# A change to a kernel

A Trainium2 kernel in raw Bass. Each change is traced through the code before it is run; then its result is given, and at the end why.

## The inputs

From the reference program:

~~~python
D_MODEL = 2048
BATCH = 1
SEQ = 256
DEPTH = 1
CHUNK = 64
Q_BLOCK = 128
HEAD_DIM = 128
SB_HEADS = 8
DN_HEADS = 8
SB_WIDTH = SB_HEADS * HEAD_DIM
DN_WIDTH = DN_HEADS * HEAD_DIM
MIX_WIDTH = SB_WIDTH + DN_WIDTH
SHORT_CONV = 4
FFN_CONV = 3
D_FF = 5632
IN_COLS = 3 * SB_WIDTH + 4 * DN_WIDTH + 2 * DN_HEADS
EPS = 1e-6
kernel_name = "sb_gdn_hybrid_convffn_block"
_drawn_inputs = setup_inputs
def setup_inputs(seed: int = 0) -> dict:
    key = jax.random.key(seed)
    ks = jax.random.split(key, 20)
    f32 = jnp.float32
    nrm = lambda k, shape, s: jax.random.normal(k, shape, f32) * s
    gain = lambda k, shape: 1.0 + 0.05 * jax.random.normal(k, shape, f32)
    dt = jnp.exp(jax.random.uniform(ks[5], (DEPTH, DN_HEADS), f32, math.log(1e-3), math.log(1e-1)))
    return {
        "x": jax.random.normal(ks[0], (BATCH, SEQ, D_MODEL), f32),
        "w_in": nrm(ks[1], (DEPTH, D_MODEL, IN_COLS), D_MODEL ** -0.5),
        "sb_out_gain": gain(ks[2], (DEPTH, HEAD_DIM)),
        "dn_conv_w": nrm(ks[3], (DEPTH, SHORT_CONV, 3 * DN_WIDTH), SHORT_CONV ** -0.5),
        "dn_a_log": jnp.log(jax.random.uniform(ks[4], (DEPTH, DN_HEADS), f32, 1.0, 16.0)),
        "dn_dt_bias": dt + jnp.log(-jnp.expm1(-dt)),
        "dn_out_gain": gain(ks[6], (DEPTH, HEAD_DIM)),
        "w_out": nrm(ks[7], (DEPTH, MIX_WIDTH, D_MODEL), MIX_WIDTH ** -0.5),
        "ln_mix_pre": gain(ks[8], (DEPTH, D_MODEL)),
        "ln_mix_post": gain(ks[9], (DEPTH, D_MODEL)),
        "w_up": nrm(ks[10], (DEPTH, D_MODEL, 2 * D_FF), D_MODEL ** -0.5),
        "ffn_conv_w": nrm(ks[11], (DEPTH, FFN_CONV, 2 * D_FF), FFN_CONV ** -0.5),
        "ffn_conv_b": nrm(ks[12], (DEPTH, 2 * D_FF), 0.01),
        "w_down": nrm(ks[13], (DEPTH, D_FF, D_MODEL), D_FF ** -0.5),
        "ln_ffn_pre": gain(ks[14], (DEPTH, D_MODEL)),
        "ln_ffn_post": gain(ks[15], (DEPTH, D_MODEL)),
    }
def setup_inputs(seed=0):
    import zlib
    import numpy as np
    out = dict(_drawn_inputs(seed))
    spreads = {}
    factors = {'dn_out_gain': 2.669, 'ffn_conv_b': 7.09}
    for name, (base, spread) in spreads.items():
        noise = np.random.default_rng([zlib.crc32(name.encode()), seed]).standard_normal(out[name].shape)
        drawn = base * np.exp(spread * noise) if base else spread * noise
        out[name] = __import__('jax').numpy.asarray(drawn.astype(out[name].dtype))
    for name, factor in factors.items():
        out[name] = (out[name] * factor).astype(out[name].dtype)
    return out
~~~

## The kernel

This version passes the check below. Parts that the changes do not touch are left out, as marked.

~~~python
from contextlib import ExitStack
import numpy as np
import concourse.bass as bass
from concourse import mybir
P = 128
T = 256
D = 2048
KT = D // P
DFF = 5632
FT = DFF // P
HEADS = 8
NJ = T // P
EPS = 1e-6
QSCALE = float(P) ** -0.5
GROUP = 4
CHUNK_K = 4
CHUNK = 2048
RAW = 4
DN_GROUPS = 6
IN_GROUPS = 14
OUT_GROUPS = 4
UP_STEPS = FT // GROUP
IN_CHUNKS = IN_GROUPS * 4
OUT_CHUNKS = OUT_GROUPS * 4
UP_CHUNKS = UP_STEPS * 8
DOWN_K = 2
DOWN_TILES = 8
HALF_CHUNKS = FT // DOWN_K
DOWN_CHUNKS = 2 * HALF_CHUNKS
CHUNKS = IN_CHUNKS + OUT_CHUNKS + UP_CHUNKS + DOWN_CHUNKS
LEVELS = 7
UNITS = HEADS * NJ
def hybrid_block_kernel(nc, x, wts, w_ba, norm_gains, head_gains, dn_conv, dn_gate, ffn_cw, ffn_cb, out):
    f32 = mybir.dt.float32
    f32r = mybir.dt.float32r
    ALU = mybir.AluOpType
    ACT = mybir.ActivationFunctionType
    ctx = ExitStack()
    with ctx:
        def sb(name, shape, dt=f32):
            return ctx.enter_context(nc.sbuf_tensor(name, shape, dt))
        def sem(name):
            return ctx.enter_context(nc.semaphore(name))
        res = sb("residual", [P, KT, T])
        raw = sb("raw", [P, RAW, CHUNK])
        w_hi = sb("w_hi", [P, 2, CHUNK], f32r)
        w_lo = sb("w_lo", [P, 2, CHUNK], f32r)
        half = sb("half", [P, 2, T])
        ident = sb("ident", [P, P])
        ones = sb("ones", [P, P])
        gains = sb("gains", [P, 4, KT])
        hgains = sb("hgains", [P, 2])
        dcw = sb("dcw", [P, 4, 24])
        fcw = sb("fcw", [P, 3, 2 * FT])
        fcb = sb("fcb", [P, 2 * FT])
        rstd = sb("rstd", [P, T])
        vrow = sb("vrow", [P, T])
        ssum = sb("ssum", [P, T])
        base = (nc.sbuf_base + 63) // 64 * 64
        xhl = nc.alloc_sbuf_tensor_at("xhl", [P, KT, 2, T], f32r, offset=base)
        down = nc.alloc_sbuf_tensor_at("down", [P, KT, T], f32, offset=base)
        dsq = nc.alloc_sbuf_tensor_at("dsq", [P, 2, T], f32, offset=base + KT * T * 4)
        base += KT * 2 * T * 4
        room = (nc.sbuf_usable_end - base) // 4
        arena = nc.alloc_sbuf_tensor_at("arena", [P, room], f32, offset=base)
        act = nc.alloc_sbuf_tensor_at("ffn_act", [P, FT, 2, T], f32r, offset=base)
        used = [0]
        def cut(n):
            a = used[0]
            used[0] += n
            assert used[0] <= room, (used[0], room)
            return arena[:, a:a + n]
        proj = cut(56 * T).rearrange("p (n t) -> p n t", t=T)
        tmat = cut(UNITS * P).rearrange("p (u n) -> p u n", n=P)
# ... lines 75 to 89 left out
        hist = arena[:, c0:c0 + 2 * (T + 3)].rearrange("p (b t) -> p b t", b=2)
        conv = arena[:, c0 + 1024:c0 + 1024 + 2 * T].rearrange("p (b t) -> p b t", b=2)
        mixo = arena[:, 0:KT * T].rearrange("p (n t) -> p n t", t=T)
        f0 = FT * 2 * T
        fhist = arena[:, f0:f0 + 4 * (T + 2)].rearrange("p (b t) -> p b t", b=4)
        f1 = f0 + 4 * (T + 2)
        fconv = arena[:, f1:f1 + 4 * T].rearrange("p (b t) -> p b t", b=4)
        gelu = arena[:, f1 + 4 * T:f1 + 8 * T].rearrange("p (b t) -> p b t", b=4)
        prod = arena[:, f1 + 8 * T:f1 + 10 * T].rearrange("p (b t) -> p b t", b=2)
        assert f1 + 10 * T <= room, (f1 + 10 * T, room)
        wba = arena[:, c0 + 2048:c0 + 2048 + 256].rearrange("p (k n) -> p k n", n=16)
        small = arena[0:8, c0 + 2304:c0 + 2304 + 6 * T].rearrange("p (r t) -> p r t", t=T)
        gate = sb("gate", [8, 8])
        cols = sb("cols", [P, 6, HEADS])
        ps = [ctx.enter_context(nc.psum_tensor(f"bank{i}", [P, 512], f32)) for i in range(8)]
        raw_full = [sem(f"raw_full{i}") for i in range(RAW)]
        hi_ready = sem("hi_ready")
        lo_ready = sem("lo_ready")
        chunk_used = sem("chunk_used")
        bank_full = sem("bank_full")
        half_ready = sem("half_ready")
        bank_free = sem("bank_free")
        small_in = sem("small_in")
        x_in = sem("x_in")
        const_ready = sem("const_ready")
        out_done = sem("out_done")
        T_ = dict()
        def s(name):
            if name not in T_:
                T_[name] = sem(name)
            return T_[name]
        sums = [0]
        def square_sum(pool, step, src, k, buf, slot):
            if k == 0:
# ... lines 124 to 126 left out
                sums[0] += 1
            else:
                step(pool.tensor_tensor(buf[:, slot, :], src[:, k, :], src[:, k, :], ALU.mult))
                ins = pool.tensor_tensor(ssum[:, :], ssum[:, :], buf[:, slot, :], ALU.add)
            if k == KT - 1:
                ins.then_inc(s("ss_ready"), 1)
            else:
                step(ins)
        spb = arena[:, a0:a0 + 8 * 512].rearrange("p (b n) -> p b n", n=512)
        AB = [spb[:, i, 0:384] for i in (0, 1)]
        SP = [spb[:, i, 0:384] for i in (2, 3)]
        AT = [spb[:, i, 0:384] for i in (4, 5)]
        VT = [spb[:, i, 0:256] for i in (6, 7)]
        osb = arena[:, a0 + 8192:a0 + 8192 + 1024].rearrange("p (b n) -> p b n", n=256)
        def l2b(i):
            return ltri[:, 4 * (i % 2):4 * (i % 2) + 4, :].rearrange("p u n -> p (u n)")
        def eg(h):
            return tmat[:, h, :]
        def neg_w(b):
            return tmat[:, 0:4, :].rearrange("p u n -> p (u n)") if b == 0 else \
                tmat[:, 8:12, :].rearrange("p u n -> p (u n)")
        def state(b):
            return tmat[:, 4:8, :].rearrange("p u n -> p (u n)") if b == 0 else \
                tmat[:, 12:16, :].rearrange("p u n -> p (u n)")
        def v_new(b, j):
            o = 8 * b + 4 * j
            return ltri[:, o:o + 4, :].rearrange("p u n -> p (u n)")
        def l2_apply(dve, i):
            dve.wait_ge(s("l2_rstd"), i + 1)
            nc.vector.tensor_tensor(proj[:, 2 * i:2 * i + 2, :], proj[:, 2 * i:2 * i + 2, :],
                                    l2b(i).rearrange("p (a t) -> p a t", t=T), ALU.mult).then_inc(s("l2_done"), 1)
        def head_norm_inv(dve, h, name, bank):
            dve.wait_ge(s(f"{name}_mm"), h + 1)
            b = osb[:, 2 + h % 2, :]
            nc.vector.tensor_scalar(b, ps[bank + h % 2][:, 0:T] if name == "on" else ps[4 + h % 2][:, 0:T],
                                    1.0 / P, EPS, ALU.mult, ALU.add).then_inc(s(f"{name}_v"), 1)
            dve.wait_ge(s(f"{name}_v"), h + 1)
            nc.vector.reciprocal(b, b).then_inc(s(f"{name}_inv"), 1)
        def dn_gate_out(dve, h):
            V = nc.vector
            dve.wait_ge(s("on_rstd"), h + 1)
            V.scalar_tensor_tensor(proj[:, h, :], proj[:, h, :], hgains[:, 1:2], osb[:, 2 + h % 2, :],
                                   ALU.mult, ALU.mult).then_inc(s("mixd_n"), 1)
            dve.wait_ge(s("mixd_n"), h + 1)
            V.tensor_tensor(proj[:, h, :], proj[:, h, :], proj[:, 24 + h, :], ALU.mult).then_inc(s("mixd_f"), 1)
            dve.wait_ge(s("mixd_hi"), h + 1)
            V.tensor_tensor(xhl[:, HEADS + h, 1, :], proj[:, h, :], xhl[:, HEADS + h, 0, :].bitcast(f32), ALU.subtract
                            ).then_inc(s("mix_lo"), 1)
        def sb_out(dve, h):
            V = nc.vector
            dve.wait_ge(s("son_rstd"), h + 1)
            V.scalar_tensor_tensor(proj[:, 32 + h, :], proj[:, 32 + h, :], hgains[:, 0:1], osb[:, 2 + h % 2, :],
                                   ALU.mult, ALU.mult).then_inc(s("mixs_f"), 1)
            dve.wait_ge(s("mixs_hi"), h + 1)
            V.tensor_tensor(xhl[:, h, 1, :], proj[:, 32 + h, :], xhl[:, h, 0, :].bitcast(f32), ALU.subtract
                            ).then_inc(s("mix_lo"), 1)
        def norm_mm(pe, h):
            pe.wait_ge(s("o_sq"), h + 1)
            if h >= 2:
                pe.wait_ge(s("on_v"), h - 1)
            nc.tensor.matmul(ps[6 + h % 2][:, 0:T], ones[:, :], osb[:, h % 2, :], start=True, stop=True
                             ).then_inc(s("on_mm"), 1)
        block = ctx.enter_context(nc.Block())
        x_v = x
        NX = 4
# ... lines 192 to 207 left out
        def _(pool):
            n = [0]
            def step(ins):
                n[0] += 1
                ins.then_inc(s("pool_step"), 1)
                pool.wait_ge(s("pool_step"), n[0])
# ... lines 214 to 219 left out
            pool.affine_select(out=sel[:, :, :], in_=sel[:, :, :], compare_op=ALU.is_equal, fill=0.0, base=0,
                               pattern=[[-1, HEADS], [0, P]], channel_multiplier=1).then_inc(s("sel_ready"), 1)
            for lv in range(LEVELS):
                w = 1 << lv
# ... lines 224 to 233 left out
            for k in range(KT):
                pool.wait_ge(s("xn_hi"), k + 1)
                pool.tensor_tensor(xhl[:, k, 1, :], full[:, k, :], xhl[:, k, 0, :].bitcast(f32), ALU.subtract
                                   ).then_inc(s("xn_lo"), 1)
            pool.wait_ge(s("proj_done"), 1)
            for i in range(8):
                pool.tensor_tensor(squ[:, 2 * i:2 * i + 2, :], proj[:, 2 * i:2 * i + 2, :], proj[:, 2 * i:2 * i + 2, :],
# ... lines 241 to 246 left out
            for h in range(HEADS):
                pool.tensor_scalar(proj[:, 32 + h, :], proj[:, 32 + h, :], QSCALE, 0.0, ALU.mult, ALU.add
                                   ).then_inc(s("sbq"), 1)
            pool.wait_ge(s("dn_done"), 1)
            step(pool.memset(xb[:, 0, 0, :], -1.0))
            pool.memset(xb[:, 0, 1, :], -1.0).then_inc(s("tri_ready"), 1)
# ... lines 253 to 267 left out
            for k in range(KT):
                pool.wait_ge(s("mixo_tile"), k + 1)
                square_sum(pool, step, mixo, k, squ[:, 0:2, :], k % 2)
            for k in range(KT):
# ... lines 272 to 278 left out
            pool.memset(fhist[:, :, 0:2], 0.0).then_inc(s("fhist_ready"), 1)
            with pool.Fori(0, UP_STEPS) as i:
                for q in range(GROUP):
                    pool.wait_ge(s("act_hi"), i * 4 + (q + 1))
                    pool.tensor_tensor(act[:, bass.ds(i * 4 + q, 1), 1, :].rearrange("p a t -> p (a t)"),
                                       prod[:, q % 2, :],
                                       act[:, bass.ds(i * 4 + q, 1), 0, :].rearrange("p a t -> p (a t)").bitcast(f32),
                                       ALU.subtract).then_inc(s("act_lo"), 1)
            for k in range(KT):
                pool.wait_ge(s("down_tile"), k + 1)
                square_sum(pool, step, down, k, dsq, k % 2)
        @block.scalar
        def _(act_e):
            def split(c, q, slot):
                act_e.wait_ge(raw_full[slot], q * 16 + 16)
                act_e.wait_ge(chunk_used, c + 1)
                nc.scalar.activation(w_hi[:, slot % 2, :], raw[:, slot, :], ACT.Copy).then_inc(hi_ready, 1)
            def halves(n, j, b, full, full_count):
                act_e.wait_ge(full, full_count)
                act_e.wait_ge(bank_free, n - 1 + 4)
                nc.scalar.activation(half[:, j % 2, :], ps[b][:, T:2 * T], ACT.Copy).then_inc(half_ready, 1)
            def group_halves(g, j):
                if j < GROUP - 1:
                    halves(g * 4 + j, j, j, bank_full, g * 3 + (j + 1))
                else:
                    halves(g * 4 + j, j, j, chunk_used, g * 4 + 6)
            def splits4(i, c0_, q0):
                for j in range(1, 5):
                    split(i * 4 + (c0_ + j), i + (q0 + j // 4), j % 4)
            act_e.dma_start(gains[:, :, :], norm_gains).then_inc(small_in, 16)
            act_e.dma_start(hgains[:, :], head_gains).then_inc(small_in, 16)
            act_e.dma_start(dcw[:, :, :], dn_conv).then_inc(small_in, 16)
            act_e.dma_start(gate[:, 0:2], dn_gate).then_inc(small_in, 16)
            act_e.dma_start(fcw[:, :, :], ffn_cw).then_inc(small_in, 16)
            act_e.dma_start(fcb[:, :], ffn_cb).then_inc(small_in, 16)
# ... lines 314 to 318 left out
            act_e.wait_ge(s("x_inv"), 1)
            nc.scalar.activation(rstd[:, :], vrow[:, :], ACT.Sqrt).then_inc(s("x_rstd"), 1)
            for k in range(KT):
                act_e.wait_ge(s("xn_f"), k + 1)
                nc.scalar.activation(xhl[:, k, 0, :], full[:, k, :], ACT.Copy).then_inc(s("xn_hi"), 1)
            act_e.wait_ge(raw_full[0], 16)
            nc.scalar.activation(w_hi[:, 0, :], raw[:, 0, :], ACT.Copy).then_inc(hi_ready, 1)
            with act_e.Fori(0, DN_GROUPS) as g:
                splits4(g, 0, 0)
                def silu(j):
                    act_e.wait_ge(s("conv_step"), g * 16 + (4 * j + 4))
                    nc.scalar.activation(proj[:, bass.ds(g * 4 + j, 1), :].rearrange("p a t -> p (a t)"),
                                         conv[:, j % 2, :], ACT.Silu).then_inc(s("silu_done"), 1)
                for j in range(GROUP):
                    group_halves(g, j)
# ... lines 334 to 342 left out
            def step(ins):
                n[0] += 1
                ins.then_inc(s("act_step"), 1)
                act_e.wait_ge(s("act_step"), n[0])
            act_e.wait_ge(s("proj_done"), 1)
            nc.scalar.activation(proj[:, 24:32, :], proj[:, 24:32, :], ACT.Silu).then_inc(s("z_done"), 1)
            nc.scalar.activation(small[:, 0, :], ps[4][0:8, 0:T], ACT.Exp, scale=-1.0).then_inc(s("eb"), 1)
            step(nc.scalar.activation(small[:, 1, :], ps[5][0:8, 0:T], ACT.Identity, bias=gate[:, 1:2]))
            step(nc.scalar.activation(small[:, 2, :], small[:, 1, :], ACT.Abs))
            step(nc.scalar.activation(small[:, 3, :], small[:, 2, :], ACT.Exp, scale=-1.0))
            nc.scalar.activation(gate[:, 2:3], gate[:, 0:1], ACT.Exp).then_inc(s("ga"), 1)
            nc.scalar.activation(small[:, 4, :], small[:, 3, :], ACT.Ln, bias=1.0).then_inc(s("ga"), 1)
            act_e.wait_ge(s("gc_ready"), 2)
# ... lines 356 to 374 left out
            for b in range(2):
                act_e.wait_ge(s("w_mm"), b + 1)
                nc.scalar.activation(neg_w(b), ps[5][:, :], ACT.Copy, scale=-1.0).then_inc(s("w_sb"), 1)
                act_e.wait_ge(s("s_mm"), b + 1)
                nc.scalar.activation(state(b), ps[6][:, :], ACT.Copy).then_inc(s("s_sb"), 1)
                for h in range(4 * b, 4 * b + 4):
                    act_e.wait_ge(s("o_mm"), h + 1)
                    nc.scalar.activation(proj[:, h, :], ps[4 + h % 2][:, 0:T], ACT.Copy).then_inc(s("o_sb"), 1)
                    if h >= 2:
                        act_e.wait_ge(s("on_mm"), h - 1)
                    nc.scalar.activation(osb[:, h % 2, :], ps[4 + h % 2][:, 0:T], ACT.Square).then_inc(s("o_sq"), 1)
                for h in range(4 * b, 4 * b + 4):
                    act_e.wait_ge(s("on_inv"), h + 1)
                    nc.scalar.activation(osb[:, 2 + h % 2, :], osb[:, 2 + h % 2, :], ACT.Sqrt).then_inc(s("on_rstd"), 1)
                    act_e.wait_ge(s("mixd_f"), h + 1)
                    nc.scalar.activation(xhl[:, HEADS + h, 0, :], proj[:, h, :], ACT.Copy).then_inc(s("mixd_hi"), 1)
            for h in range(HEADS + 1):
                if h < HEADS:
# ... lines 393 to 404 left out
            for h in range(HEADS + 1):
                if h < HEADS:
                    act_e.wait_ge(s("so_sb"), h + 1)
                    if h >= 2:
                        act_e.wait_ge(s("son_mm"), h - 1)
                    nc.scalar.activation(osb[:, h % 2, :], proj[:, 32 + h, :], ACT.Square).then_inc(s("so_sq"), 1)
                if h:
# ... lines 412 to 415 left out
                    act_e.wait_ge(s("mixs_f"), g + 1)
                    nc.scalar.activation(xhl[:, g, 0, :], proj[:, 32 + g, :], ACT.Copy).then_inc(s("mixs_hi"), 1)
            with act_e.Fori(IN_GROUPS, IN_GROUPS + OUT_GROUPS) as g:
                splits4(g, 0, 0)
                for j in range(GROUP):
                    group_halves(g, j)
            for stage, (inv, rs) in enumerate((("m_inv", "m_rstd"), ("h_inv", "h_rstd"))):
                act_e.wait_ge(s(inv), 1)
                nc.scalar.activation(rstd[:, :], vrow[:, :], ACT.Sqrt).then_inc(s(rs), 1)
            for k in range(KT):
                act_e.wait_ge(s("hn_f"), k + 1)
                nc.scalar.activation(xhl[:, k, 0, :], full[:, k, :], ACT.Copy).then_inc(s("hn_hi"), 1)
            UC = IN_CHUNKS + OUT_CHUNKS
            def gelu_tile(i, q):
                act_e.wait_ge(s("fconv_step"), i * 24 + (3 * q + 3))
                act_e.wait_ge(s("prod_ready"), i * 4 + (q + 1))
                nc.scalar.activation(gelu[:, q, :], fconv[:, q % 2, :], ACT.Gelu_apprx_tanh
                                     ).then_inc(s("gelu_done"), 1)
            def act_hi(i, q):
                act_e.wait_ge(s("prod_ready"), i * 4 + (q + 5))
                nc.scalar.activation(act[:, bass.ds(i * 4 + q, 1), 0, :].rearrange("p a t -> p (a t)"),
                                     prod[:, q % 2, :], ACT.Copy).then_inc(s("act_hi"), 1)
            def up_group(g, work):
                for q in range(GROUP):
                    split(g * 4 + (q + 1), g + (q + 1) // 4, (q + 1) % 4)
                    work(q)
                for q in range(GROUP):
                    group_halves(g, q)
            up_group(UC // 4, lambda q: None)
            with act_e.Fori(0, UP_STEPS - 1) as i:
                up_group(i * 2 + (UC // 4 + 1), lambda q: gelu_tile(i, q))
                up_group(i * 2 + (UC // 4 + 2), lambda q: act_hi(i, q))
            up_group(UC // 4 + 2 * UP_STEPS - 1, lambda q: gelu_tile(UP_STEPS - 1, q))
            DC = UC + UP_CHUNKS
            for hf in range(2):
                c = DC + hf * HALF_CHUNKS
                last = hf == 1
                n_here = HALF_CHUNKS - (1 if last else 0)
                k = 1
                while (c + k) % 4:
                    split(c + k, (c + k) // 4, (c + k) % 4)
                    if hf == 0:
                        act_hi(UP_STEPS - 1, k - 1)
                    k += 1
                if hf == 0:
                    act_hi(UP_STEPS - 1, GROUP - 1)
                turns = (n_here - k + 1) // 4
                with act_e.Fori(0, turns) as r:
                    for j in range(4):
                        split(r * 4 + (c + k + j), r + (c + k) // 4, j)
                for k in range(k + 4 * turns, n_here + 1):
                    split(c + k, (c + k) // 4, (c + k) % 4)
                for j in range(DOWN_TILES):
                    if j < DOWN_TILES - 1:
                        halves(DC + hf * DOWN_TILES + j, j, j, bank_full, DC // 4 * 3 + hf * (DOWN_TILES - 1) + j + 1)
                    else:
                        halves(DC + hf * DOWN_TILES + j, j, j, chunk_used, c + HALF_CHUNKS + 2)
            act_e.wait_ge(s("f_inv"), 1)
            nc.scalar.activation(rstd[:, :], vrow[:, :], ACT.Sqrt).then_inc(s("f_rstd"), 1)
        @block.vector
        def _(dve):
            V = nc.vector
            n = [0]
            def step(ins):
                n[0] += 1
                ins.then_inc(s("dve_step"), 1)
                dve.wait_ge(s("dve_step"), n[0])
            def split(c, slot):
                dve.wait_ge(hi_ready, c + 1)
                V.tensor_tensor(w_lo[:, slot % 2, :], raw[:, slot, :], w_hi[:, slot % 2, :].bitcast(f32), ALU.subtract
                                ).then_inc(lo_ready, 1)
            def added(n_, j, b, out_):
                dve.wait_ge(half_ready, n_ + 1)
                return V.tensor_tensor(out_, ps[b][:, 0:T], half[:, j % 2, :], ALU.add).then_inc(bank_free, 1)
            def splits4(i, c0_):
                for j in range(1, 5):
                    split(i * 4 + (c0_ + j), j % 4)
            V.memset(vrow[:, 0:1], 0.0).then_inc(bank_free, 4)
            V.memset(vrow[:, 1:2], 0.0).then_inc(chunk_used, 2)
            V.memset(vrow[:, 2:3], 0.0).then_inc(s("silu_done"), 2)
            dve.wait_ge(s("x_sq"), NX)
            V.tensor_reduce(ssum[:, :], proj[:, 0:KT, :].rearrange("p k t -> p t k"), mybir.AxisListType.X, ALU.add
                            ).then_inc(s("x_ss"), 1)
            dve.wait_ge(s("xsum_mm"), 1)
            step(V.tensor_scalar(vrow[:, :], ps[4][:, 0:T], 1.0 / D, EPS, ALU.mult, ALU.add))
            V.reciprocal(vrow[:, :], vrow[:, :]).then_inc(s("x_inv"), 1)
            dve.wait_ge(small_in, 16 * 7)
            dve.wait_ge(s("x_rstd"), 1)
            for k in range(KT):
                V.scalar_tensor_tensor(full[:, k, :], res[:, k, :], gains[:, 0, k:k + 1], rstd[:, :], ALU.mult, ALU.mult
                                       ).then_inc(s("xn_f"), 1)
            split(0, 0)
            dve.wait_ge(s("pool_step"), 2)
            with dve.Fori(0, DN_GROUPS) as g:
                splits4(g, 0)
                for j in range(GROUP):
                    b = j % 2
                    dve.wait_ge(s("silu_done"), g * 4 + (j + 1))
                    added(g * 4 + j, j, j, hist[:, b, 3:3 + T])
                    for tap in range(4):
                        if tap:
                            dve.wait_ge(s("conv_step"), g * 16 + (4 * j + tap))
                        else:
                            dve.wait_ge(bank_free, g * 4 + (j + 1 + 4))
                        src = hist[:, b, tap:tap + T]
                        w = dcw[:, tap, bass.ds(g * 4 + j, 1)]
                        if tap == 0:
                            V.tensor_scalar(conv[:, b, :], src, w, None, ALU.mult).then_inc(s("conv_step"), 1)
                        else:
                            V.scalar_tensor_tensor(conv[:, b, :], src, w, conv[:, b, :], ALU.mult, ALU.add
                                                   ).then_inc(s("conv_step"), 1)
            with dve.Fori(DN_GROUPS, IN_GROUPS) as g:
                splits4(g, 0)
                for j in range(GROUP):
                    added(g * 4 + j, j, j, proj[:, bass.ds(g * 4 + j, 1), :].rearrange("p a t -> p (a t)"))
            dve.wait_ge(s("silu_done"), 4 * DN_GROUPS + 2)
            dve.wait_ge(bank_free, 4 * IN_GROUPS + 4)
            step(V.memset(vrow[:, 0:1], 0.0))
            V.memset(vrow[:, 0:1], 0.0).then_inc(s("proj_done"), 1)
            dve.wait_ge(s("eb"), 1)
            step(V.tensor_scalar(small[:, 0, :], small[:, 0, :], 1.0, None, ALU.add))
            step(V.reciprocal(rows[:, 0, :], small[:, 0, :]))
            dve.wait_ge(s("ga"), 2)
            step(V.scalar_tensor_tensor(small[:, 1, :], small[:, 1, :], 0.0, small[:, 4, :], ALU.max, ALU.add))
            step(V.tensor_scalar(small[:, 1, :], small[:, 1, :], gate[:, 2:3], -1.0, ALU.mult, ALU.mult))
            step(V.memset(small[:, 2, :], 1.0))
            for j in range(NJ):
                V.tensor_tensor_scan(rows[:, 1, j * P:(j + 1) * P], small[:, 2, 0:P], small[:, 1, j * P:(j + 1) * P],
                                     0.0, ALU.mult, ALU.add).then_inc(s("gc_ready"), 1)
            dve.wait_ge(s("eg_row"), 1)
            V.tensor_tensor(rows[:, 2, :], rows[:, 0, :], small[:, 5, :], ALU.mult).then_inc(s("bg_row"), 1)
            dve.wait_ge(s("cols_mm"), 1)
            V.tensor_copy(cols[:, :, :].rearrange("p r h -> p (r h)"), ps[6][:, 0:48]).then_inc(s("cols_sb"), 1)
            for i in range(8):
                dve.wait_ge(s("l2_mm"), i + 1)
                if i >= 2:
                    dve.wait_ge(s("l2_done"), i - 1)
                step(V.tensor_scalar(l2b(i), ps[4 + i % 2][:, :], EPS, None, ALU.add))
                V.reciprocal(l2b(i), l2b(i)).then_inc(s("l2_inv"), 1)
                if i >= 1:
                    l2_apply(dve, i - 1)
            l2_apply(dve, 7)
            for h in range(HEADS):
                b = h % 2
                dve.wait_ge(s("bc_mm"), h + 1)
# ... lines 561 to 563 left out
                for j in range(NJ):
                    ins = V.tensor_scalar(dm[:, b, j * P:(j + 1) * P], ps[4 + b][:, T + j * P:T + (j + 1) * P],
                                          cols[:, j, h:h + 1], 0.0, ALU.subtract, ALU.min)
                ins.then_inc(s("ddiff"), 1)
                dve.wait_ge(s("a_mm"), h + 1)
# ... lines 569 to 587 left out
            dve.wait_ge(s("lmask_ready"), LEVELS)
            dve.wait_ge(s("tok_sb"), HEADS)
            def level_b(i):
                lv, g = divmod(i, 4)
                if i >= 2:
                    dve.wait_ge(s("x_mm"), i - 1)
                m = lmask[:, lv, :].rearrange("p (a c) -> p a c", a=1).to_broadcast([P, 4, P])
                V.tensor_tensor(bb[:, g % 2, :, :], ltri[:, 4 * g:4 * g + 4, :], m, ALU.mult).then_inc(s("b_ready"), 1)
# ... lines 596 to 604 left out
                if i + 2 < 4 * LEVELS:
                    level_b(i + 2)
            for b in range(2):
                dve.wait_ge(s("u_mm"), b + 1)
                V.tensor_copy(v_new(b, 0), ps[4][:, :]).then_inc(s("v0_sb"), 1)
                dve.wait_ge(s("v1_mm"), b + 1)
                V.tensor_copy(v_new(b, 1), ps[7][:, :]).then_inc(s("v1_sb"), 1)
                for h in range(4 * b, 4 * b + 4):
                    head_norm_inv(dve, h, "on", 6)
                    if h % 4:
                        dn_gate_out(dve, h - 1)
                dn_gate_out(dve, 4 * b + 3)
            V.memset(vrow[:, 0:1], 0.0).then_inc(s("dn_done"), 1)
            for h in range(HEADS + 1):
                if h < HEADS:
                    b = h % 2
                    dve.wait_ge(s("ln_ready"), h + 1)
                    if h >= 2:
                        dve.wait_ge(s("c_mm"), h - 1)
                    V.scalar_tensor_tensor(SP[b], ps[4 + b][:, 0:384], 0.0, AB[b], ALU.max, ALU.add
                                           ).then_inc(s("sp_ready"), 1)
                    dve.wait_ge(s("vt_mm"), h + 1)
                    V.tensor_copy(VT[b], ps[6][:, 0:T]).then_inc(s("vt_sb"), 1)
                if h:
                    dve.wait_ge(s("av_mm"), h)
                    V.tensor_copy(proj[:, 32 + h - 1, :], ps[7][:, 0:T]).then_inc(s("so_sb"), 1)
            for h in range(HEADS):
                head_norm_inv(dve, h, "son", 6)
                if h:
                    sb_out(dve, h - 1)
            sb_out(dve, HEADS - 1)
            with dve.Fori(IN_GROUPS, IN_GROUPS + OUT_GROUPS) as g:
                splits4(g, 0)
                for j in range(GROUP):
                    dve.wait_ge(half_ready, g * 4 + (j + 1))
                    V.tensor_tensor(mixo[:, bass.ds(g * 4 + (j - 4 * IN_GROUPS), 1), :].rearrange("p a t -> p (a t)"),
                                    ps[j][:, 0:T], half[:, j % 2, :], ALU.add).then_inc(bank_free, 1)
                    dve.wait_ge(bank_free, g * 4 + (j + 5))
                    V.memset(vrow[:, 0:1], 0.0).then_inc(s("mixo_tile"), 1)
            def inverse(idx, name, bank):
                dve.wait_ge(s("ss_mm"), idx)
                step(V.tensor_scalar(vrow[:, :], ps[bank][:, 0:T], 1.0 / D, EPS, ALU.mult, ALU.add))
                V.reciprocal(vrow[:, :], vrow[:, :]).then_inc(s(name), 1)
            inverse(1, "m_inv", 4)
            dve.wait_ge(s("m_rstd"), 1)
            for k in range(KT):
                step(V.scalar_tensor_tensor(mixo[:, k, :], mixo[:, k, :], gains[:, 1, k:k + 1], rstd[:, :],
                                            ALU.mult, ALU.mult))
                V.tensor_tensor(res[:, k, :], res[:, k, :], mixo[:, k, :], ALU.add).then_inc(s("h_tile"), 1)
            inverse(2, "h_inv", 4)
            dve.wait_ge(s("h_rstd"), 1)
            for k in range(KT):
                V.scalar_tensor_tensor(full[:, k, :], res[:, k, :], gains[:, 2, k:k + 1], rstd[:, :], ALU.mult, ALU.mult
                                       ).then_inc(s("hn_f"), 1)
            dve.wait_ge(s("fhist_ready"), 1)
            dve.wait_ge(s("hn_lo"), KT)
            UC = IN_CHUNKS + OUT_CHUNKS
            def ffn_conv(i, part, q):
                b = 2 * part + q % 2
                if part == 0:
                    dve.wait_ge(s("gelu_done"), i * 4 + (q + 1))
                else:
                    dve.wait_ge(s("prod_ready"), i * 4 + (q + 3))
                col = bass.ds(i * 4 + (part * FT + q), 1)
                for k in range(3):
                    src = fhist[:, q, k:k + T]
                    if k == 0:
                        ins = V.tensor_scalar(fconv[:, b, :], src, fcw[:, 0, col], fcb[:, col], ALU.mult, ALU.add)
                    else:
                        dve.wait_ge(s("fconv_step"), i * 24 + (12 * part + 3 * q + k))
                        ins = V.scalar_tensor_tensor(fconv[:, b, :], src, fcw[:, k, col], fconv[:, b, :],
                                                     ALU.mult, ALU.add)
                    ins.then_inc(s("fconv_step"), 1)
            def value_tile(i, q):
                ffn_conv(i, 1, q)
                dve.wait_ge(s("fconv_step"), i * 24 + (12 + 3 * q + 3))
                dve.wait_ge(s("gelu_done"), i * 4 + (q + 3))
                dve.wait_ge(s("act_lo"), i * 4 + (q + 1))
                V.tensor_tensor(prod[:, q % 2, :], gelu[:, q, :], fconv[:, 2 + q % 2, :], ALU.mult
                                ).then_inc(s("prod_ready"), 1)
            def up_group(g, work, steps):
                for q in range(GROUP):
                    split(g * 4 + (q + 1), (q + 1) % 4)
                    work(q)
                if steps is not None:
                    dve.wait_ge(s("fconv_step"), steps)
                for q in range(GROUP):
                    added(g * 4 + q, q, q, fhist[:, q, 2:2 + T])
                dve.wait_ge(bank_free, g * 4 + 8)
            V.memset(vrow[:, 0:1], 0.0).then_inc(s("gelu_done"), 2)
            V.memset(vrow[:, 1:2], 0.0).then_inc(s("prod_ready"), 4)
            V.memset(vrow[:, 2:3], 0.0).then_inc(s("act_lo"), 2)
            up_group(UC // 4, lambda q: None, None)
            with dve.Fori(0, UP_STEPS - 1) as i:
                up_group(i * 2 + (UC // 4 + 1), lambda q: ffn_conv(i, 0, q), i * 24 + 12)
                up_group(i * 2 + (UC // 4 + 2), lambda q: value_tile(i, q), i * 24 + 24)
            up_group(UC // 4 + 2 * UP_STEPS - 1, lambda q: ffn_conv(UP_STEPS - 1, 0, q), (UP_STEPS - 1) * 24 + 12)
            DC = UC + UP_CHUNKS
            for hf in range(2):
                c = DC + hf * HALF_CHUNKS
                n_here = HALF_CHUNKS - (1 if hf == 1 else 0)
                k = 1
                while (c + k) % 4:
                    split(c + k, (c + k) % 4)
                    if hf == 0:
                        value_tile(UP_STEPS - 1, k - 1)
                    k += 1
                if hf == 0:
                    value_tile(UP_STEPS - 1, GROUP - 1)
                turns = (n_here - k + 1) // 4
                with dve.Fori(0, turns) as r:
                    for j in range(4):
                        split(r * 4 + (c + k + j), j)
                for k in range(k + 4 * turns, n_here + 1):
                    split(c + k, (c + k) % 4)
                for j in range(DOWN_TILES):
                    t_ = hf * DOWN_TILES + j
                    added(DC + t_, j, j, down[:, t_, :])
                    dve.wait_ge(bank_free, DC + t_ + 5)
                    V.memset(vrow[:, 0:1], 0.0).then_inc(s("down_tile"), 1)
            inverse(3, "f_inv", 0)
            dve.wait_ge(s("f_rstd"), 1)
            for k in range(KT):
                step(V.scalar_tensor_tensor(down[:, k, :], down[:, k, :], gains[:, 3, k:k + 1], rstd[:, :],
                                            ALU.mult, ALU.mult))
                V.tensor_tensor(res[:, k, :], res[:, k, :], down[:, k, :], ALU.add).then_inc(s("y_ready"), 1)
        @block.tensor
        def _(pe):
            M = nc.tensor.matmul
            def group(c, n_, kchunks=4):
                for q in range(4):
                    pe.wait_ge(lo_ready, c + (q + 1))
                    for j in range(GROUP):
                        if q == 0:
                            pe.wait_ge(bank_free, n_ + (j + 1))
                        for kk in range(CHUNK_K):
                            k = CHUNK_K * q + kk
# ... lines 742 to 744 left out
                            last = M(ps[j][:, 0:T], w_lo[:, q % 2, w], xhl[:, k, 0, :],
                                     start=False, stop=(k == KT - 1), skip_group_check=True)
                        if q == 3 and j < GROUP - 1:
                            last.then_inc(bank_full, 1)
                    last.then_inc(chunk_used, 1)
            pe.wait_ge(const_ready, 2)
            pe.wait_ge(s("x_ss"), 1)
# ... lines 752 to 798 left out
            pe.wait_ge(s("t_init"), 1)
            pe.wait_ge(s("tok_sb"), HEADS)
            def x_mm(i):
                lv, g = divmod(i, 4)
                pe.wait_ge(s("b_ready"), i + 1)
                if lv:
                    pe.wait_ge(s("t_ready"), 4 * (lv - 1) + g + 1)
                if i >= 2:
                    pe.wait_ge(s("x_sb"), i - 1)
                for u in range(4):
                    last = M(ps[4 + g % 2][:, u * P:(u + 1) * P], bb[:, g % 2, u, :], tmat[:, 4 * g + u, :],
                             start=True, stop=True)
                last.then_inc(s("x_mm"), 1)
# ... lines 812 to 826 left out
            for b in range(2):
# ... lines 828 to 863 left out
                norm_mm(pe, 4 * b + 3)
            pe.wait_ge(s("sbq"), HEADS)
            pe.wait_ge(s("dn_done"), 1)
            pe.wait_ge(s("tri_ready"), 2)
            for h in range(HEADS + 1):
# ... lines 869 to 899 left out
            for h in range(HEADS):
# ... lines 901 to 903 left out
                M(ps[4 + h % 2][:, 0:T], ones[:, :], osb[:, h % 2, :], start=True, stop=True).then_inc(s("son_mm"), 1)
            pe.wait_ge(s("mix_lo"), 2 * HEADS)
            with pe.Fori(IN_GROUPS, IN_GROUPS + OUT_GROUPS) as g:
                group(g * 4, g * 4)
# ... lines 908 to 912 left out
            UC = IN_CHUNKS + OUT_CHUNKS
            with pe.Fori(UC // 4, UC // 4 + 2 * UP_STEPS) as g:
                group(g * 4, g * 4)
            DC = UC + UP_CHUNKS
            pe.wait_ge(s("act_lo"), FT - 4 + 2)
            def down_chunk(c, k, slot, first, lastc, hf):
                pe.wait_ge(lo_ready, c + 1)
                for j in range(DOWN_TILES):
                    if first and (hf or j < 4):
                        pe.wait_ge(bank_free, (DC + j + 1) if hf == 0 else (DC + j + 5))
                    for kk in range(DOWN_K):
                        w = slice(kk * 1024 + j * P, kk * 1024 + (j + 1) * P)
# ... lines 925 to 930 left out
                    if lastc and j < DOWN_TILES - 1:
                        last.then_inc(bank_full, 1)
                last.then_inc(chunk_used, 1)
            for hf in range(2):
                c = DC + hf * HALF_CHUNKS
                for k in range(2):
                    down_chunk(c + k, 2 * k, (c + k) % 2, k == 0, False, hf)
                with pe.Fori(1, HALF_CHUNKS // 2 - 1) as r:
                    for k in range(2):
                        down_chunk(r * 2 + (c + k), r * 4 + 2 * k, (c + k) % 2, False, False, hf)
                pe.wait_ge(s("act_lo"), FT + 2)
                for k in range(HALF_CHUNKS - 2, HALF_CHUNKS):
                    down_chunk(c + k, 2 * k, (c + k) % 2, False, k == HALF_CHUNKS - 1, hf)
            pe.wait_ge(s("ss_ready"), 3)
            M(ps[0][:, 0:T], ones[:, :], ssum[:, :], start=True, stop=True).then_inc(s("ss_mm"), 1)
def weight_chunks(w_in, w_out, w_up, w_down):
    def by_columns(w):
        k, n = w.shape
        return w.reshape(k // (CHUNK_K * P), CHUNK_K, P, n // 512, 512).transpose(3, 0, 2, 1, 4).reshape(-1, P, CHUNK)
    sb3, dn3 = 3 * HEADS * P, 3 * HEADS * P
    z = HEADS * P
    w_in = np.concatenate([w_in[:, sb3:sb3 + dn3 + z], w_in[:, 0:sb3]], axis=1)
    up = by_columns(w_up).reshape(2, UP_STEPS, 4, P, CHUNK).transpose(1, 0, 2, 3, 4).reshape(-1, P, CHUNK)
    dn = w_down.reshape(HALF_CHUNKS, DOWN_K, P, 2, 1024).transpose(3, 0, 2, 1, 4).reshape(-1, P, CHUNK)
    return np.concatenate([by_columns(w_in), by_columns(w_out), up, dn], axis=0)
def kernel(**inputs):
# ... lines 957 to 978 left out
    for name, v in arrays.items():
        v = _np.ascontiguousarray(v)
        feed[f"in_{name}"] = v
        args.append(nc.dram_tensor(f"in_{name}", v.shape, _mybir.dt.from_np(v.dtype), kind="ExternalInput").ap())
    out = nc.dram_tensor("out_y", (P, KT, T), _mybir.dt.float32, kind="ExternalOutput").ap()
# ... lines 984 to 988 left out
~~~

## The check

Each version is built for the chip and then run in the instruction-level simulator with its race detector on. The run must end, and the outputs must be finite and agree with the reference within bounds. A version can fail by a data race, a semaphore race, a deadlock, NaN or inf, wrong values, a read of memory that it has not written, or a refusal by the build. The simulator fills memory that was never written with NaN and refuses most reads of bytes that still belong to an earlier tile.

## Change 1, to the kernel above

~~~diff
--- before.py
+++ after.py
@@ -55,7 +55,9 @@
         fcb = sb("fcb", [P, 2 * FT])
         rstd = sb("rstd", [P, T])
         vrow = sb("vrow", [P, T])
+        mark = sb("mark", [P, 4])
         ssum = sb("ssum", [P, T])
+        halfs = [half[:, 0, :], half[:, 1, :], rstd[:, :], vrow[:, :]]
         base = (nc.sbuf_base + 63) // 64 * 64
         xhl = nc.alloc_sbuf_tensor_at("xhl", [P, KT, 2, T], f32r, offset=base)
         down = nc.alloc_sbuf_tensor_at("down", [P, KT, T], f32, offset=base)
@@ -295,8 +297,8 @@
                 nc.scalar.activation(w_hi[:, slot % 2, :], raw[:, slot, :], ACT.Copy).then_inc(hi_ready, 1)
             def halves(n, j, b, full, full_count):
                 act_e.wait_ge(full, full_count)
-                act_e.wait_ge(bank_free, n - 1 + 4)
-                nc.scalar.activation(half[:, j % 2, :], ps[b][:, T:2 * T], ACT.Copy).then_inc(half_ready, 1)
+                act_e.wait_ge(bank_free, n + 1)
+                nc.scalar.activation(halfs[j % 4], ps[b][:, T:2 * T], ACT.Copy).then_inc(half_ready, 1)
             def group_halves(g, j):
                 if j < GROUP - 1:
                     halves(g * 4 + j, j, j, bank_full, g * 3 + (j + 1))
@@ -435,17 +437,36 @@
                 act_e.wait_ge(s("prod_ready"), i * 4 + (q + 5))
                 nc.scalar.activation(act[:, bass.ds(i * 4 + q, 1), 0, :].rearrange("p a t -> p (a t)"),
                                      prod[:, q % 2, :], ACT.Copy).then_inc(s("act_hi"), 1)
-            def up_group(g, work):
-                for q in range(GROUP):
-                    split(g * 4 + (q + 1), g + (q + 1) // 4, (q + 1) % 4)
-                    work(q)
+            def split_in(g, q):
+                split(g * 4 + (q + 1), g + (q + 1) // 4, (q + 1) % 4)
+            def evacuate(g):
                 for q in range(GROUP):
                     group_halves(g, q)
-            up_group(UC // 4, lambda q: None)
+            def gate_slots(i, g):
+                for q in range(3):
+                    gelu_tile(i, q)
+                    if q < 2:
+                        split_in(g, q + 2)
+                evacuate(g)
+            UG = UC // 4
+            for q in range(GROUP):
+                split_in(UG, q)
+            evacuate(UG)
+            split_in(UG + 1, 0)
+            split_in(UG + 1, 1)
             with act_e.Fori(0, UP_STEPS - 1) as i:
-                up_group(i * 2 + (UC // 4 + 1), lambda q: gelu_tile(i, q))
-                up_group(i * 2 + (UC // 4 + 2), lambda q: act_hi(i, q))
-            up_group(UC // 4 + 2 * UP_STEPS - 1, lambda q: gelu_tile(UP_STEPS - 1, q))
+                gate_slots(i, i * 2 + (UG + 1))
+                nxt = i * 2 + (UG + 2)
+                split_in(nxt, 0)
+                gelu_tile(i, 3)
+                for q in range(3):
+                    split_in(nxt, q + 1)
+                    act_hi(i, q)
+                evacuate(nxt)
+                split_in(i * 2 + (UG + 3), 0)
+                act_hi(i, 3)
+                split_in(i * 2 + (UG + 3), 1)
+            gate_slots(UP_STEPS - 1, UG + 2 * UP_STEPS - 1)
             DC = UC + UP_CHUNKS
             for hf in range(2):
                 c = DC + hf * HALF_CHUNKS
@@ -455,9 +476,13 @@
                 while (c + k) % 4:
                     split(c + k, (c + k) // 4, (c + k) % 4)
                     if hf == 0:
-                        act_hi(UP_STEPS - 1, k - 1)
+                        if k == 1:
+                            gelu_tile(UP_STEPS - 1, 3)
+                        else:
+                            act_hi(UP_STEPS - 1, k - 2)
                     k += 1
                 if hf == 0:
+                    act_hi(UP_STEPS - 1, GROUP - 2)
                     act_hi(UP_STEPS - 1, GROUP - 1)
                 turns = (n_here - k + 1) // 4
                 with act_e.Fori(0, turns) as r:
@@ -486,13 +511,13 @@
                                 ).then_inc(lo_ready, 1)
             def added(n_, j, b, out_):
                 dve.wait_ge(half_ready, n_ + 1)
-                return V.tensor_tensor(out_, ps[b][:, 0:T], half[:, j % 2, :], ALU.add).then_inc(bank_free, 1)
+                return V.tensor_tensor(out_, ps[b][:, 0:T], halfs[j % 4], ALU.add).then_inc(bank_free, 1)
             def splits4(i, c0_):
                 for j in range(1, 5):
                     split(i * 4 + (c0_ + j), j % 4)
-            V.memset(vrow[:, 0:1], 0.0).then_inc(bank_free, 4)
-            V.memset(vrow[:, 1:2], 0.0).then_inc(chunk_used, 2)
-            V.memset(vrow[:, 2:3], 0.0).then_inc(s("silu_done"), 2)
+            V.memset(mark[:, 0:1], 0.0).then_inc(bank_free, 4)
+            V.memset(mark[:, 1:2], 0.0).then_inc(chunk_used, 2)
+            V.memset(mark[:, 2:3], 0.0).then_inc(s("silu_done"), 2)
             dve.wait_ge(s("x_sq"), NX)
             V.tensor_reduce(ssum[:, :], proj[:, 0:KT, :].rearrange("p k t -> p t k"), mybir.AxisListType.X, ALU.add
                             ).then_inc(s("x_ss"), 1)
@@ -530,8 +555,8 @@
                     added(g * 4 + j, j, j, proj[:, bass.ds(g * 4 + j, 1), :].rearrange("p a t -> p (a t)"))
             dve.wait_ge(s("silu_done"), 4 * DN_GROUPS + 2)
             dve.wait_ge(bank_free, 4 * IN_GROUPS + 4)
-            step(V.memset(vrow[:, 0:1], 0.0))
-            V.memset(vrow[:, 0:1], 0.0).then_inc(s("proj_done"), 1)
+            step(V.memset(mark[:, 0:1], 0.0))
+            V.memset(mark[:, 0:1], 0.0).then_inc(s("proj_done"), 1)
             dve.wait_ge(s("eb"), 1)
             step(V.tensor_scalar(small[:, 0, :], small[:, 0, :], 1.0, None, ALU.add))
             step(V.reciprocal(rows[:, 0, :], small[:, 0, :]))
@@ -614,7 +639,7 @@
                     if h % 4:
                         dn_gate_out(dve, h - 1)
                 dn_gate_out(dve, 4 * b + 3)
-            V.memset(vrow[:, 0:1], 0.0).then_inc(s("dn_done"), 1)
+            V.memset(mark[:, 0:1], 0.0).then_inc(s("dn_done"), 1)
             for h in range(HEADS + 1):
                 if h < HEADS:
                     b = h % 2
@@ -638,9 +663,9 @@
                 for j in range(GROUP):
                     dve.wait_ge(half_ready, g * 4 + (j + 1))
                     V.tensor_tensor(mixo[:, bass.ds(g * 4 + (j - 4 * IN_GROUPS), 1), :].rearrange("p a t -> p (a t)"),
-                                    ps[j][:, 0:T], half[:, j % 2, :], ALU.add).then_inc(bank_free, 1)
+                                    ps[j][:, 0:T], halfs[j % 4], ALU.add).then_inc(bank_free, 1)
                     dve.wait_ge(bank_free, g * 4 + (j + 5))
-                    V.memset(vrow[:, 0:1], 0.0).then_inc(s("mixo_tile"), 1)
+                    V.memset(mark[:, 0:1], 0.0).then_inc(s("mixo_tile"), 1)
             def inverse(idx, name, bank):
                 dve.wait_ge(s("ss_mm"), idx)
                 step(V.tensor_scalar(vrow[:, :], ps[bank][:, 0:T], 1.0 / D, EPS, ALU.mult, ALU.add))
@@ -691,9 +716,9 @@
                 for q in range(GROUP):
                     added(g * 4 + q, q, q, fhist[:, q, 2:2 + T])
                 dve.wait_ge(bank_free, g * 4 + 8)
-            V.memset(vrow[:, 0:1], 0.0).then_inc(s("gelu_done"), 2)
-            V.memset(vrow[:, 1:2], 0.0).then_inc(s("prod_ready"), 4)
-            V.memset(vrow[:, 2:3], 0.0).then_inc(s("act_lo"), 2)
+            V.memset(mark[:, 0:1], 0.0).then_inc(s("gelu_done"), 2)
+            V.memset(mark[:, 1:2], 0.0).then_inc(s("prod_ready"), 4)
+            V.memset(mark[:, 2:3], 0.0).then_inc(s("act_lo"), 2)
             up_group(UC // 4, lambda q: None, None)
             with dve.Fori(0, UP_STEPS - 1) as i:
                 up_group(i * 2 + (UC // 4 + 1), lambda q: ffn_conv(i, 0, q), i * 24 + 12)
@@ -721,7 +746,7 @@
                     t_ = hf * DOWN_TILES + j
                     added(DC + t_, j, j, down[:, t_, :])
                     dve.wait_ge(bank_free, DC + t_ + 5)
-                    V.memset(vrow[:, 0:1], 0.0).then_inc(s("down_tile"), 1)
+                    V.memset(mark[:, 0:1], 0.0).then_inc(s("down_tile"), 1)
             inverse(3, "f_inv", 0)
             dve.wait_ge(s("f_rstd"), 1)
             for k in range(KT):
~~~

### Trace

1. Hunks in order.
- Allocation: `mark` [P,4] is new. `halfs` lists half[0], half[1], `rstd`, `vrow`.
- ACT `halves`: waits `bank_free >= n + 1` and writes `halfs[j % 4]`.
- ACT up phase: splits, `gelu_tile`, `act_hi` and evacuations are reordered.
- ACT down entry: `gelu_tile(10,3)` moves here, and `act_hi` shifts by one.
- DVE `added` and the mixo add read `halfs[j % 4]`.
- All dummy memsets go from `vrow` to `mark`. The increments are unchanged.

2. Slot reuse. `bank_free` starts at 4 and rises once per add, so `n + 1` means n-3 adds, tiles 0..n-4. Slot n%4 was last read by add n-4. At n=3 the wait is 4, met by the initial memset. At n=74 (j=2) it is 75, so adds 0..70 are done and slot 2's last reader was 70. In the down phase n = 160+8hf+j, and 160%4=0, so j%4 = n%4. At n=175 the wait is 176, so adds 0..171 are done. The count is exact.

3. PSUM banks with the deeper lead. ACT may be up to three tiles ahead of the DVE add, reading bank n%4, or j of 0..7 in the down phase, while DVE reads a lower tile's bank. Within any window of four tiles the banks differ. PE writes bank j again after `bank_free >= n_ + j + 1`, that is after the previous group's add j, which itself follows half j. For the second down half, DC+j+5 means add j of the first half is done. The Trainium skill describes collisions per bank and quadrant, and none arises here.

4. `rstd` as slot 2. First use: n=2. Could DVE still read `rstd` for `full`? ACT passed `xn_f >= 16` before its first group, so all sixteen readers finished. After OUT, ACT's Sqrt writes `rstd` following `m_inv`. DVE reaches that after `bank_free >= 76` for add 71, so add 70 has completed. The h stage: each mixo multiply reading `rstd` goes through `step`, before `h_inv`. The up phase's n=74 write comes after ACT waited `hn_f >= 16`. The final Sqrt follows `f_inv`, after DVE waited `bank_free >= 180`. All are closed.

5. `vrow` as slot 3. Sqrt reads `vrow` on ACT, DVE then waits `x_rstd`, and ACT's later slot-3 write follows `xn_f`. `inverse(1)` overwrites `vrow` after add 71 completed. `inverse(2)` comes after `m_rstd`. `inverse(3)` comes after add 175 completed. Could a dummy memset strike live half data? All printed ones now name `mark`: three initial, two at proj_done, dn_done, mixo_tile, three before up, and down_tile. Nobody reads `mark`. The omitted lines are not judged.

6. ACT split coverage. UG=18. Prologue: chunks 73..76, then 77 and 78. Trip i=0: `gate_slots` on group 19 splits 79 and 80; group 20 splits 81..84; then 85, 86. Middle trip i=5: 119, 120, 121..124, 125, 126. Last trip i=9: it ends with 157, 158. The final `gate_slots` on group 39 splits 159 and 160. The down phase starts with 161. No chunk is missed or doubled, and ascending order keeps raw slots and `hi_ready` counts aligned. For q=3, slot 0 and raw count g+1 are right.

7. Does `w_hi` reuse hold with splits ahead? Each split c still waits `chunk_used >= c + 1`, meaning chunk c-2 is used, which required its `lo_ready`. Both readers of slot c%2 are finished.

8. Can the gate part deadlock? Group 19, i=0: DVE splits 77 and convolves tile 0, needing `gelu_done >= 1` from the initial 2. ACT gelu 0, split 79 (needs chunk 77 used; its lo comes from DVE's first split). DVE conv 1 needs 2. ACT gelu 1, split 80. DVE conv 2 needs 3, gelu 0. ACT gelu 2. DVE conv 3 needs 4, gelu 1, already given. ACT evacuates with chunk 79's lo available from DVE's third split. DVE adds wait for halves and, before them, for DVE's own `fconv_step >= 12`. Gelu 3 is not needed by anything before that.

9. Value part, group 20. ACT splits 81, whose wait is chunk 79 used. Gelu 3 needs `fconv_step >= 12`, reached before the adds. DVE value 0 needs `gelu_done >= 3`, held. ACT splits 82, waiting for chunk 80; PE needs the group-19 adds, which DVE does before splitting 81. `act_hi` 0 needs prod 0. Split 83, `act_hi` 1, split 84, `act_hi` 2 follow products 0, 1, 2. Value 2 needs `act_lo >= 3`, tile 0, supplied by `act_hi` 0. Value 3 needs `gelu_done >= 6`, gelu 3, done. Evacuation of 20 requires chunk 83, whose lo comes from DVE's third split.

10. Trip tail. Split 85 needs chunk 83 used. `act_hi` 3 needs product 3, which DVE issues before its adds. Split 86 needs chunk 84, which needs the group-20 adds; their halves are already evacuated. Next trip's value 1 needs `act_lo >= 6`, tile 3 of trip 0, whose `act_hi` is already issued. No cycle.

11. Data hazards of late gelu 3. It reads `fconv[1]`. The next writer is conv(i+1,0,1), waiting `gelu_done >= 4i + 6`, all four gelus of trip i. The value convolutions write slots 2 and 3. `gelu[:, 3]` is rewritten after `prod_ready >= 4i + 4`, the previous trip's product 3. `prod[q%2]` is overwritten only after `act_lo` of q-2, which follows `act_hi` of q-2 through Pool's wait. Sound.

12. Final trip, i=10. ACT: split 161, gelu 3, split 162, `act_hi` 0, split 163, `act_hi` 1, then 2, 3. DVE: split and value 0, 1, 2, then value 3. Split 162 needs chunk 160; PE's gate `act_lo >= 42` covers tiles 0..39, given by trip 9. Value 3 needs `gelu_done >= 46`, initial 2 plus 44, reached with gelu 3. Products 2 and 3 need `act_lo` of tiles 0 and 1, both supplied earlier. The PE wait `act_lo >= 46` is reached after `act_hi` 3. `down_chunk` and `group` are partly left out, but their printed waits suffice here.

13. Space. `mark` adds 16 bytes. Printed tensors before `base` sum to 90120 bytes and become 90136; both round to 90176 if allocation is dense from zero. With xhl's 32768 and the FFN end of 26120 floats (104480 bytes), the end is 227424, below 229376. With 32-byte padding `base` rounds to 90176 too. The placement of `gate` and `cols`, allocated after the fixed-offset tensors, depends on the allocator and is left as a small residual doubt.

14. Operand legality: `halfs[2]` and `halfs[3]` are f32 [P,T] SBUF views like the half slots. ACT reads PSUM and writes SBUF. The DVE add takes one PSUM input and one SBUF input, within the one-PSUM-input rule of the Trainium skill's PSUM page.

15. Weighing: no fault followed. The riskiest access is ACT's half write into `rstd` right after a norm; ACT's `xn_f` and `hn_f` waits to 16 close it. The reordered gelu 3 is closed by `gelu_done >= 4i + 6`. The forecast is a pass, with slight doubt on allocator placement and omitted lines.

Verdict before the run: it passes the check (chance of passing: 88 in 100).

### Result

The version read memory that it had not written, or went out of bounds.

~~~text
RuntimeError: Attempt to read data for sbuf tensor gate (id: 27) accessed memory that's potentially conflicting with
  - xhl_49 (line 62, 
~~~

## Trying a fix

The message's first line says that a read of `gate` (id 27) touches memory conflicting with another tensor; its second names `xhl_49` at line 62 and is cut there. `base` is rounded from `nc.sbuf_base`, while `gate` is allocated afterwards from the ordinary allocator. With 32-byte padding, likely here, the earlier tensors, counted from zero, ended at 90144, so the 32-byte `gate` filled the gap below `base` at 90176. The added `mark = sb("mark", [P, 4])` takes that gap, putting `gate` on `xhl`. ACT loads `gate`, writes `xhl`, then reads `gate[:, 1:2]`. A repair can return the gap. Moving `gate` earlier would shrink the arena, whose left-out cuts are unseen. The 8-byte `hgains` has 24 padding bytes, enough for `mark`. `cols` keeps its former place.

~~~diff
--- before.py
+++ after.py
@@ -50,5 +50,5 @@
         ones = sb("ones", [P, P])
         gains = sb("gains", [P, 4, KT])
-        hgains = sb("hgains", [P, 2])
+        hgains = sb("hgains", [P, 6])
         dcw = sb("dcw", [P, 4, 24])
         fcw = sb("fcw", [P, 3, 2 * FT])
@@ -56,5 +56,5 @@
         rstd = sb("rstd", [P, T])
         vrow = sb("vrow", [P, T])
-        mark = sb("mark", [P, 4])
+        mark = hgains[:, 2:6]
         ssum = sb("ssum", [P, T])
         halfs = [half[:, 0, :], half[:, 1, :], rstd[:, :], vrow[:, :]]
@@ -309,5 +309,5 @@
                     split(i * 4 + (c0_ + j), i + (q0 + j // 4), j % 4)
             act_e.dma_start(gains[:, :, :], norm_gains).then_inc(small_in, 16)
-            act_e.dma_start(hgains[:, :], head_gains).then_inc(small_in, 16)
+            act_e.dma_start(hgains[:, 0:2], head_gains).then_inc(small_in, 16)
             act_e.dma_start(dcw[:, :, :], dn_conv).then_inc(small_in, 16)
             act_e.dma_start(gate[:, 0:2], dn_gate).then_inc(small_in, 16)
~~~

`hgains` grows from 8 to 24 bytes within one 32-byte unit, so every later tensor and `base` should return to the passing layout and `gate` again ends at `base`. The DMA writes columns 0 and 1, while DVE's memsets write columns 2 to 4, so their bytes are disjoint. The risks are a left-out whole-tensor use of `hgains`, different allocator padding, or a later fault in the reordered up phase. The semaphore counts there held when traced, so a pass is likely. Chance of passing: 88 in 100.

The patched version passed the check.

The run confirms that giving the gap below `base` back to `gate` clears the fault, and that no second one was hidden; the patched version was not run on a chip. The 32-byte padding stays inferred. The patch cures the fault, adds no order and gives up nothing of change 1. `cols` still shares bytes with `xhl`, kept apart only in time; allocating `gate` and `cols` before `base` would mend that, if the arena has room.

## Why change 1 failed

A fixed-offset tensor does not reserve its bytes: `alloc_sbuf_tensor_at` evidently leaves the allocator's pointer alone, so a later `sb` call can share them. The rule comes from the code and the message. Before the change `gate` was protected by rounding alone, and `cols` by time: written at `cols_sb`, after the projections, and before `mixs_hi` rewrites those bytes. A chip would read activations as gate parameters.

The trace in hindsight. Step 13 reached the place and stopped. It wrote "With 32-byte padding `base` rounds to 90176 too" and left the placement of `gate` and `cols` as "a small residual doubt". Equal `base` was taken for equal layout; the gap between `nc.sbuf_base` and `base` was never computed.

Even in the dense case, where the gap goes from 56 to 40 bytes and `gate` fits, `cols` at 192 bytes could not have fitted. That should have shown that late `sb` calls share bytes with `xhl`, and led to a check of lifetimes.

Step 14 checked the operands of `halfs` but not whether `gate` still held its data at its reads. Step 15 then weighed this doubt as slight and wrote "no fault followed", which is false; the access that failed was the read of `gate`, not the half write into `rstd`. The recounted values in steps 2 to 12 (waits, chunks, slots) hold, and the patched version passed with them unchanged.

To carry over. When a tensor is added or resized before a fixed-offset region whose base is rounded up from the allocator's pointer, recompute the rounding gap with padded sizes and place every tensor allocated after it. One that lands on the region is safe only if neither side overwrites data that the other still needs. An unchanged base does not mean an unchanged layout.
